# A change to a kernel

A Trainium2 kernel in raw Bass for eight cores. Each change is traced through the code before it is run; then its result is given, and at the end why.

## The inputs

From the reference program:

~~~python
D_MODEL = 1024
BATCH = 8
SEQ = 2048
DEPTH = 1
CTX_LEN = 256
GRID_W = 64
CHUNK = 64
EPS = 1e-6
RET_HEADS = 4
RET_DK = 256
RET_DV = 512
RET_QK = RET_HEADS * RET_DK
RET_V = RET_HEADS * RET_DV
ROPE_THETA = 10000.0
ROPE_FREQS = RET_DK // 4
SSD_INNER = 2 * D_MODEL
SSD_HEADDIM = 64
SSD_HEADS = SSD_INNER // SSD_HEADDIM
SSD_GROUPS = 8
SSD_HPG = SSD_HEADS // SSD_GROUPS
SSD_STATE = 128
SSD_BC = SSD_GROUPS * SSD_STATE
SSD_CONV_W = 5
SSD_CONV_DIM = SSD_INNER + 2 * SSD_BC
SSD_NORM_GROUP = SSD_INNER // SSD_GROUPS
N_BRANCH = 2
IN_SIZES = (RET_QK, RET_QK, RET_V, RET_V, SSD_INNER, SSD_CONV_DIM, 2 * SSD_HEADS, N_BRANCH * D_MODEL)
IN_OFFSETS = tuple(int(o) for o in np.cumsum(IN_SIZES)[:-1])
IN_DIM = int(sum(IN_SIZES))
def setup_inputs(seed: int = 0) -> dict:
    key = jax.random.key(seed)
    ks = jax.random.split(key, 20)
    nrm = lambda k, shape, scale: jax.random.normal(k, shape, jnp.float32) * scale
    x = nrm(ks[0], (BATCH, SEQ, D_MODEL), 1.0)
    c = nrm(ks[1], (BATCH, D_MODEL), 1.0)
    ctx = nrm(ks[2], (BATCH, CTX_LEN, D_MODEL), 1.0)
    c_ctx = nrm(ks[3], (D_MODEL,), 1.0)
    w_mod = nrm(ks[4], (DEPTH, D_MODEL, 3 * D_MODEL), 0.5 * D_MODEL ** -0.5)
    b_mod = nrm(ks[5], (DEPTH, 3 * D_MODEL), 0.02)
    norm_pre_w = 1.0 + nrm(ks[6], (DEPTH, D_MODEL), 0.02)
    norm_post_w = 1.0 + nrm(ks[7], (DEPTH, D_MODEL), 0.02)
    w_in = nrm(ks[8], (DEPTH, D_MODEL, IN_DIM), D_MODEL ** -0.5)
    gamma0 = 1.0 - 2.0 ** (-5.0 - np.arange(RET_HEADS))
    ret_decay = (jnp.asarray(np.log(gamma0 / (1.0 - gamma0)), jnp.float32)[None, None, :]
                 + nrm(ks[9], (DEPTH, 2, RET_HEADS), 0.1))
    ret_gn_w = 1.0 + nrm(ks[10], (DEPTH, RET_V), 0.02)
    ssd_conv_w = nrm(ks[11], (DEPTH, SSD_CONV_W, SSD_CONV_DIM), SSD_CONV_W ** -0.5)
    ssd_conv_b = nrm(ks[12], (DEPTH, SSD_CONV_DIM), 0.02)
    dt0 = jnp.exp(jax.random.uniform(ks[13], (DEPTH, 2, SSD_HEADS), jnp.float32,
                                     float(np.log(1e-3)), float(np.log(1e-1))))
    ssd_dt_bias = dt0 + jnp.log(-jnp.expm1(-dt0))
    ssd_a_log = jnp.log(jax.random.uniform(ks[14], (DEPTH, 2, SSD_HEADS), jnp.float32, 1.0, 16.0))
    ssd_D = 1.0 + nrm(ks[15], (DEPTH, SSD_HEADS), 0.1)
    ssd_norm_w = 1.0 + nrm(ks[16], (DEPTH, SSD_INNER), 0.02)
    w_ret_o = nrm(ks[17], (DEPTH, RET_V, D_MODEL), RET_V ** -0.5)
    w_ssd_o = nrm(ks[18], (DEPTH, SSD_INNER, D_MODEL), SSD_INNER ** -0.5)
    w_out = nrm(ks[19], (DEPTH, D_MODEL, D_MODEL), D_MODEL ** -0.5)
    return {'x': x, 'c': c, 'ctx': ctx, 'c_ctx': c_ctx, 'w_mod': w_mod, 'b_mod': b_mod,
            'norm_pre_w': norm_pre_w, 'norm_post_w': norm_post_w, 'w_in': w_in,
            'ret_decay': ret_decay, 'ret_gn_w': ret_gn_w, 'ssd_conv_w': ssd_conv_w,
            'ssd_conv_b': ssd_conv_b, 'ssd_dt_bias': ssd_dt_bias, 'ssd_a_log': ssd_a_log,
            'ssd_D': ssd_D, 'ssd_norm_w': ssd_norm_w, 'w_ret_o': w_ret_o, 'w_ssd_o': w_ssd_o,
            'w_out': w_out}
~~~

## The kernel

This version passes the check below. Parts that the changes do not touch are left out, as marked.

~~~python
import numpy as np
import ml_dtypes
from contextlib import ExitStack
import concourse.bass as bass
import concourse.mybir as mybir
from concourse.bass_utils import run_bass_kernel_spmd
F32 = mybir.dt.float32
BF16 = mybir.dt.bfloat16
AF = mybir.ActivationFunctionType
ALU = mybir.AluOpType
EPS = 1e-6
NTOK = 2304
NCTX = 256
NLAT = 2048
V_NPW, V_BMOD, V_CONVW, V_CONVB, V_GNW, V_SNW, NV = 0, 8, 32, 192, 224, 240, 256
R_NPOST, R_BG, R_D, R_DTB, R_ALOG, R_RDEC, NR = 0, 1024, 2048, 2080, 2144, 2208, 2216
RS = 2048
C_TRI, C_L, C_ONES, NC_SSD = 0, 256, 512, 640
class Counts:
    def __init__(self, nc, stack, table):
# ... lines 21 to 27 stand in the diff
        name = self.AGAIN.get(name, name)
        if name not in self.sems:
            self.sems[name] = self.stack.enter_context(self.nc.semaphore("s_" + name))
            self.n[name] = 0
        return self.sems[name], name
    def step(self, name, *key):
        s, b = self.base(name)
        self.n[b] += 1
        self.seen[(name,) + key] = (name, self.n[b])
        return s, 1
    def dma(self, name, *key):
        s, b = self.base(name)
        self.n[b] += 16
        self.seen[(name,) + key] = (name, self.n[b])
        return s, 16
    def at(self, name, *key):
        return self.sem(name), self.table.get((name,) + key, (name, 1))[1]
    def slot(self, name, slot, *key):
        s, b = self.base(name + str(slot))
        self.n[b] += 16
        self.seen[(name,) + key] = (name + str(slot), self.n[b])
        return s, 16
    def landed(self, name, *key):
        got = self.table.get((name,) + key, (name + "0", 1))
        return self.sem(got[0]), got[1]
def emit_program(table):
    nc = bass.Bass("TRN2", target_bir_lowering=False)
    def din(name, shape, dt=F32):
        return nc.dram_tensor(name, list(shape), dt, kind="ExternalInput").ap()
    x_d = din("x", [NLAT, 1024])
    ctx_d = din("ctx", [NCTX, 1024])
    cct_d = din("cct", [128, 16])
    w_mod_d = din("w_mod", [1024, 3072])
    w_in_d = din("w_in", [1024, 14400])
    w_ret_o_d = din("w_ret_o", [2048, 1024])
    w_ssd_o_d = din("w_ssd_o", [2048, 1024])
    w_out_d = din("w_out", [1024, 1024])
    vecs_d = din("vecs", [128, NV])
    rows_d = din("rows", [1, NR])
    identb_d = din("identb", [128, 128], BF16)
    ropet_d = din("ropet", [128, 2 * NLAT])
    dlt_d = din("dlt", [128, 512])
    io_d = din("io", [128, 512])
    erc_d = din("erc", [47, 4096], BF16)
    ko_d = din("ko", [128, 4])
    ssdc_d = din("ssdc", [128, NC_SSD])
    negm_d = din("negm", [128, 1024], BF16)
    identf_d = din("identf", [128, 128])
    out_d = nc.dram_tensor("out", [NLAT, 1024], F32, kind="ExternalOutput").ap()
    gt_d = nc.dram_tensor("gt_scr", [1, 1024], F32, kind="Internal").ap()
    EC_d = nc.dram_tensor("ec_scr", [8, 16, 2, 4, 128], F32, kind="Internal").ap()
    XA_d = nc.dram_tensor("xa_scr", [3, 64, NLAT], BF16, kind="Internal").ap()
    YA_d = nc.dram_tensor("ya_scr", [3, 64, NLAT], BF16, kind="Internal").ap()
    yrT_d = nc.dram_tensor("yrT_scr", [2048, NLAT], BF16, kind="Internal").ap()
    ysT_d = nc.dram_tensor("ysT_scr", [2048, NLAT], BF16, kind="Internal").ap()
    w_in_v = w_in_d.rearrange("(kc p) n -> p kc n", p=128)
    w_mod_v = w_mod_d.rearrange("(kc p) n -> p kc n", p=128)
    pe, dve, act, pool, sp = nc.tensor, nc.vector, nc.scalar, nc.gpsimd, nc.sync
    engines = (("pe", pe), ("dve", dve), ("act", act), ("pool", pool), ("sp", sp))
    with ExitStack() as st:
        ct = Counts(nc, st, table)
        uid = [0]
        def sb(name, shape, dt, stack=st):
            uid[0] += 1
            return stack.enter_context(nc.sbuf_tensor("s%d_%s" % (uid[0], name), list(shape), dt))
        ps_all = st.enter_context(nc.psum_tensor("ps_all", [128, 4096], F32))
        def bank(i, n=1):
            return ps_all[:, i * 512:(i + n) * 512]
        def join(label):
            for name, e in engines:
                if name != "sp":
# ... lines 99 to 111 left out
        shf = sb("shf", [128, 8, 2], F32)
# ... lines 113 to 116 left out
        def stage_h(ph):
            wst = [sb("wst0_%d" % i, [128, 8, 256], F32, ph) for i in range(2)]
            rowsb = sb("rowsb", [128, 2048], F32, ph)
            Gt = sb("Gt0", [128, 1024], F32, ph)
            cct = sb("cct", [128, 8, 2], F32, ph)
            scc = sb("scc", [128, 8, 2], F32, ph)
            sccrep = sb("sccrep", [128, 8, 128], F32, ph)
            modv = sb("modv", [128, 24, 2], F32, ph)
# ... lines 125 to 132 left out
            def on_sp():
# ... lines 134 to 138 left out
                for u in range(12):
                    if u >= 2:
                        sp.wait_ge(*ct.at("modmm", u - 2))
                    sp.dma_start(out=wst[u % 2][:], in_=w_mod_v[:, :, u * 256:(u + 1) * 256]).then_inc(*ct.slot("wmod", u % 2, u))
                for t in range(18):
                    src = ctx_d[t * 128:(t + 1) * 128, :] if t < 2 else x_d[(t - 2) * 128:(t - 1) * 128, :]
                    if t >= 3:
                        sp.wait_ge(*ct.at("xb", t - 3))
                    sp.dma_start(out=xt[t % 3][:], in_=src).then_inc(*ct.slot("xin", t % 3, t))
                sp.wait_ge(*ct.at("gt", 1))
                sp.dma_start(out=gt_d[:, :], in_=Gt[0:1, :]).then_inc(*ct.dma("gtst", 0))
                for j in range(2):
                    sp.dma_start(out=ropet[:, j, :], in_=ropet_d[:, j * NLAT:(j + 1) * NLAT]).then_inc(*ct.dma("ropet", j))
            def on_pe():
                pe.wait_ge(*ct.at("sccrep", 0))
                for u in range(12):
                    pe.wait_ge(*ct.landed("wmod", u))
# ... lines 156 to 160 left out
                    if u >= 8:
                        for kc in range(8):
                            ins = pe.matmul(ps_gate[:, (u - 8) * 256:(u - 7) * 256], lhsT=sccrep[:, kc, :], rhs=wst[u % 2][:, kc, :],
# ... lines 164 to 172 left out
            def on_act():
# ... lines 174 to 179 left out
                for t in range(18):
                    act.wait_ge(*ct.landed("xin", t))
# ... lines 182 to 186 left out
            def on_dve():
                dve.wait_ge(*ct.at("scc", 0))
                dve.tensor_copy(out=sccrep[:], in_=scc[:, :, 0:1].broadcast_to([128, 8, 128])).then_inc(*ct.step("sccrep", 0))
                dve.wait_ge(*ct.at("nlg", 1))
                dve.tensor_scalar(out=lg[:], in0=nlg[:], scalar1=-1.0, scalar2=None, op0=ALU.mult)
                dve.wait_ge(*ct.at("aexp", 0))
                dve.tensor_scalar(out=Aneg[:], in0=Aneg[:], scalar1=-1.0, scalar2=None, op0=ALU.mult)
                dve.wait_ge(*ct.at("modmm", 11))
                dve.tensor_tensor(out=modv[:], in0=ps_mod.rearrange("p (a b) -> p a b", b=2),
                                  in1=vecs[:, V_BMOD:V_BMOD + 24].unsqueeze(2).broadcast_to([128, 24, 2]), op=ALU.add).then_inc(*ct.step("modv", 0))
                dve.tensor_tensor(out=Gt[:], in0=ps_gate, in1=rowsb[:, 1024:2048], op=ALU.add).then_inc(*ct.step("gt", 0))
                dve.wait_ge(*ct.at("modv", 0))
                dve.scalar_tensor_tensor(out=sc1[:], in0=modv[:, 8:16, :], scalar=1.0,
                                         in1=vecs[:, V_NPW:V_NPW + 8].unsqueeze(2).broadcast_to([128, 8, 2]),
                                         op0=ALU.add, op1=ALU.mult)
                dve.tensor_copy(out=shf[:], in_=modv[:, 0:8, :]).then_inc(*ct.step("shf", 0))
                dve.wait_ge(*ct.at("gt", 0))
                dve.tensor_tensor(out=Gt[:], in0=Gt[:], in1=rowsb[:, 0:1024], op=ALU.mult).then_inc(*ct.step("gt", 1))
                dve.wait_ge(*ct.at("shf", 0))
                for t in range(18):
# ... lines 207 to 212 left out
                    dve.tensor_scalar(out=xb[t % 2][:], in0=xt[t % 3][:], scalar1=rs[:, t:t + 1], scalar2=None, op0=ALU.mult).then_inc(*ct.step("xb", t))
                    dve.wait_ge(*ct.at("xtr", t))
                    for kc in range(8):
                        ins = dve.tensor_scalar(out=hT[:, kc, t * 128:(t + 1) * 128], in0=pst[t % 2][:, kc * 128:(kc + 1) * 128],
                                                scalar1=sc1[:, kc, which:which + 1], scalar2=shf[:, kc, which:which + 1], op0=ALU.mult, op1=ALU.add)
                    ins.then_inc(*ct.step("hT", t))
            def on_pool():
                pool.wait_ge(*ct.at("xb", 8))
                for u in range(4):
                    c0 = (1024, 0, 2048, 4096)[u]
                    pool.dma_start(out=wR[u][:], in_=w_in_v[:, :, c0:c0 + (256 if u < 2 else 512)]).then_inc(*ct.slot("wr", u, 0, u))
# ... lines 224 to 228 left out
        def stage_r(ph):
# ... lines 230 to 278 left out
            def on_sp():
# ... lines 280 to 282 left out
                for h in range(4):
                    for c in range(8):
# ... lines 285 to 287 left out
                        sp.dma_start(out=dst, in_=yT[n % 2][:]).then_inc(*ct.slot("yst", n % 2, n))
                sp.wait_ge(*ct.landed("yst", 30))
                sp.wait_ge(*ct.landed("yst", 31))
            def on_pe():
# ... lines 292 to 296 left out
                def k_context(h):
                    ps = begin(("kc", h))
                    pe.wait_ge(*ct.landed("wr", h, 0))
# ... lines 300 to 304 left out
                def kq(kind, h, b):
                    if kind == "q":
                        pe.wait_ge(*ct.landed("wr", h, 1))
# ... lines 308 to 316 left out
                def vg(kind, h, t):
# ... lines 318 to 320 left out
                    if t == 0:
                        pe.wait_ge(*ct.landed("wr", h, 2 if kind == "v" else 3))
# ... lines 323 to 411 left out
                for h in range(4):
                    k_transposes(h, 0)
                    for s in range(9):
                        if s < 8:
                            if s == 0:
                                pe.wait_ge(*ct.landed("wr", h, 1))
# ... lines 418 to 537 left out
            def on_dve():
                def mask(h):
                    dve.wait_ge(*ct.at("t1", h))
                    dve.scalar_tensor_tensor(out=Th[h % 2][:], in0=dlt[:], scalar=nlg[:, h:h + 1], in1=Th[h % 2][:],
                                             op0=ALU.mult, op1=ALU.max).then_inc(*ct.step("mx", h))
                def rope(kind, h, b, t):
# ... lines 544 to 548 left out
                    for j in range(2):
                        tab = ropet[:, j, tok(b)]
                        if kind == "k":
                            ins = dve.tensor_tensor(out=rt[n % 2][:, 2 * t + j, :], in0=ubank(u), in1=tab, op=ALU.mult)
                        else:
                            ins = dve.scalar_tensor_tensor(out=rt[n % 2][:, 2 * t + j, :], in0=ubank(u), scalar=1.0 / 16.0, in1=tab, op0=ALU.mult, op1=ALU.mult)
                        ins.then_inc(*ct.step("rm", kind, h, b, 2 * t + j))
                def back_update(h, s):
# ... lines 557 to 562 left out
                    else:
                        dve.wait_ge(*ct.at("Sb", h, s - 1))
                        dve.scalar_tensor_tensor(out=S32[:], in0=S32[:], scalar=g256[:, 4 + h:5 + h], in1=bank(b0, 2), op0=ALU.mult, op1=ALU.add).then_inc(*ct.step("sbu", h, s))
                def fwd_update(h, c):
# ... lines 567 to 570 left out
                    else:
                        dve.wait_ge(*ct.at("Sf", h, c))
                        dve.scalar_tensor_tensor(out=S32[:], in0=S32[:], scalar=g256[:, h:h + 1], in1=bank(2, 2), op0=ALU.mult, op1=ALU.add).then_inc(*ct.step("sfu", h, c))
                def masked(h, c):
# ... lines 575 to 581 left out
                    dve.tensor_tensor(out=Mr[c % 2][:].rearrange("p a b -> p (a b)"), in0=bank(4), in1=Th[h % 2][:], op=ALU.mult).then_inc(*ct.step("M", h, c))
                def scaled_q(h, c):
# ... lines 584 to 591 left out
                    dve.tensor_tensor(out=Qs[c % 2][:], in0=QT[:, :, c * 256:(c + 1) * 256].unsqueeze(1).broadcast_to([128, 2, 2, 256]),
                                      in1=rfb[h % 2][:].unsqueeze(2).broadcast_to([128, 2, 2, 256]), op=ALU.mult).then_inc(*ct.step("Qs", h, c))
                def y_out(h, c, it):
                    n = h * 8 + c
                    dve.wait_ge(*ct.at("ytr", h, c, it))
                    if it == 0 and n >= 2:
                        dve.wait_ge(*ct.landed("yst", n - 2))
# ... lines 599 to 607 left out
                for h in range(4):
# ... lines 609 to 615 left out
                    for c in range(8):
# ... lines 617 to 631 left out
                        dve.scalar_tensor_tensor(out=nmr[c % 2][:], in0=mv[c % 2][:, :, 0], scalar=-1.0, in1=rstd[c % 2][:],
                                                 op0=ALU.mult, op1=ALU.mult).then_inc(*ct.step("nmr", h, c))
# ... lines 634 to 641 left out
            def on_pool():
                def weights(h, u):
# ... lines 644 to 646 left out
                    pool.dma_start(out=wR[u][:], in_=w_in_v[:, :, c0:c0 + (256 if u < 2 else 512)]).then_inc(*ct.slot("wr", u, h, u))
                def rope_sums(kind, h, b):
# ... lines 649 to 653 left out
                    pool.tensor_tensor(out=dst[:, 1, t0:t0 + 512], in0=rt[n % 2][:, 1, :], in1=rt[n % 2][:, 2, :], op=ALU.add).then_inc(*ct.step("rsum", kind, h, b, 1))
# ... lines 655 to 660 left out
                for h in range(4):
# ... lines 662 to 665 left out
                    for c in range(8):
# ... lines 667 to 669 left out
                        pool.tensor_scalar(out=rstd[c % 2][:], in0=mv[c % 2][:, :, 1], scalar1=EPS, scalar2=None, op0=ALU.add).then_inc(*ct.step("veps", h, c))
                        pool.wait_ge(*ct.at("veps", h, c))
                        pool.tensor_tensor(out=rstd[c % 2][:], in0=rstd[c % 2][:], in1=mhalf[:], op=ALU.pow).then_inc(*ct.step("rstd", h, c))
                        for it in range(2):
# ... lines 674 to 679 left out
                            pool.tensor_tensor(out=yg[it][:], in0=yn[it][:], in1=Gs[(2 * c + it) % 4][:], op=ALU.mult).then_inc(*ct.step("yg", h, c, it))
# ... lines 681 to 698 left out
        def stage_p(ph):
# ... lines 700 to 737 left out
            def on_pe():
                pe.wait_ge(*ct.landed("wdt", 0))
# ... lines 740 to 765 left out
            def on_act():
# ... lines 767 to 786 left out
                for s in (1, 2):
                    act.wait_ge(*ct.at("res", "A", s))
                    act.activation(out=spA[s][:], in_=rA[:], func=AF.Copy).then_inc(*ct.step("spl", "A", s))
                    act.wait_ge(*ct.at("res", "Y", s))
                    act.activation(out=spY[s][:], in_=rY[:], func=AF.Copy).then_inc(*ct.step("spl", "Y", s))
            def on_dve():
                for b, (t0, t1) in enumerate(((0, 8), (8, 16), (16, 18))):
                    dve.wait_ge(*ct.at("dtmm", t1 - 1))
                    dve.tensor_tensor(out=xd[:, t0:t1, :], in0=bank(b)[:, 0:(t1 - t0) * 64].rearrange("p (a b) -> p a b", b=64),
                                      in1=rowss[:, R_DTB - RS:R_DTB - RS + 64].unsqueeze(1).broadcast_to([128, t1 - t0, 64]), op=ALU.add).then_inc(*ct.step("xdt", b))
                dve.wait_ge(*ct.at("xdt", 2))
                dve.scalar_tensor_tensor(out=ee[:].rearrange(flat), in0=xd[:].rearrange(flat), scalar=-1.0, in1=xd[:].rearrange(flat),
                                         op0=ALU.mult, op1=ALU.min).then_inc(*ct.step("nab", 0))
                dve.wait_ge(*ct.at("sp2", 0))
                dve.scalar_tensor_tensor(out=dt[:].rearrange(flat), in0=xd[:].rearrange(flat), scalar=0.0, in1=ee[:].rearrange(flat),
                                         op0=ALU.max, op1=ALU.add).then_inc(*ct.step("dts", 0))
                dve.wait_ge(*ct.at("dts", 0))
                dve.tensor_tensor(out=aa[:], in0=dt[:], in1=Aneg[:].unsqueeze(1).broadcast_to([128, 18, 64]), op=ALU.mult).then_inc(*ct.step("aa", 0))
                dve.tensor_scalar(out=lnd[:].rearrange(flat), in0=dt[:].rearrange(flat), scalar1=1e-37, scalar2=None, op0=ALU.max).then_inc(*ct.step("lnd", 0))
                for d in range(2):
                    dve.wait_ge(*ct.at("wrx", d, 1))
                    dve.tensor_tensor(out=wall[:, d, :, :], in0=wr[:, d, :, :], in1=dt[:, :, d * 32:(d + 1) * 32], op=ALU.mult)
# ... lines 809 to 817 left out
                for s in (1, 2):
                    dve.wait_ge(*ct.at("spl", "A", s - 1))
                    if s == 2:
                        dve.wait_ge(*ct.at("res", "A", 1))
                    dve.tensor_tensor(out=rA[:], in0=(AT if s == 1 else rA)[:], in1=spA[s - 1][:], op=ALU.subtract).then_inc(*ct.step("res", "A", s))
                    dve.wait_ge(*ct.at("spl", "Y", s - 1))
                    if s == 2:
                        dve.wait_ge(*ct.at("res", "Y", 1))
                    dve.tensor_tensor(out=rY[:], in0=(YT if s == 1 else rY)[:], in1=spY[s - 1][:], op=ALU.subtract).then_inc(*ct.step("res", "Y", s))
            def on_pool():
                pool.dma_start(out=wdt[:], in_=w_in_v[:, :, 12288:12352]).then_inc(*ct.slot("wdt", 0, 0))
# ... lines 829 to 835 left out
        def stage_s(ph):
# ... lines 837 to 902 left out
            def on_sp():
                def quad(m):
# ... lines 905 to 907 left out
                    for d in range(2):
                        r0 = d * 32 + g * 4
                        sp.dma_start(out=ER[32 * d:32 * d + 3, m % 2, :, :], in_=XA_d[:, r0:r0 + 4, q * 512:(q + 1) * 512]).then_inc(*ct.slot("erow", m % 2, m, "x", d))
                        for s in range(3):
                            sp.dma_start(out=EL[32 * d + 3 + 4 * s:32 * d + 7 + 4 * s, m % 2, :], in_=YA_d[s, r0:r0 + 4, q * 512:(q + 1) * 512]).then_inc(*ct.slot("erow", m % 2, m, s, d))
                def ec_load(n):
                    if n >= 2:
                        sp.wait_ge(*ct.at("Cs", (n - 2) // 16, (n - 2) % 16))
                    sp.dma_start(out=ecb[n % 2][:].rearrange("p d r i -> p (d r i)"),
                                 in_=EC_d[n // 16, n % 16, :, :, :].rearrange("(o d) r i -> o (d r i)", o=1).partition_broadcast(128)).then_inc(*ct.slot("ecl", n % 2, n))
                def y_store(g, p):
                    n = g * 8 + p
                    sp.wait_ge(*ct.at("fin", g, p))
                    sp.dma_start(out=ysT_d[g * 256:(g + 1) * 256, p * 256:(p + 1) * 256].rearrange("(fc p) t -> p fc t", p=128), in_=ysT[n % 2][:]).then_inc(*ct.slot("ysd", n % 2, n))
# ... lines 922 to 941 left out
                for n in (62, 63):
                    sp.wait_ge(*ct.landed("ysd", n))
            def on_pe():
# ... lines 945 to 949 left out
                def project(u):
# ... lines 951 to 953 left out
                    if b == 0:
                        pe.wait_ge(*ct.landed("ws", g, k))
# ... lines 956 to 958 left out
                def z_unit(u):
                    ps = begin(u)
                    g, blk, fc = u[1:]
                    if blk == 0 and fc == 0:
                        pe.wait_ge(*ct.landed("ws", g, 4))
# ... lines 964 to 966 left out
                def exponents(g, c):
                    m = g * 4 + c // 4
                    for d in range(2):
# ... lines 970 to 973 left out
                        if c % 4 == 0 and d == 0:
                            pe.wait_ge(*ct.landed("erow", m, 2, 1))
# ... lines 976 to 1180 left out
            def on_dve():
                def tap(g, k, kk):
                    wk = vecs[:, V_CONVW + kk * 32 + chan(g, k):V_CONVW + kk * 32 + chan(g, k) + 1]
                    u = 0 if k < 3 else 260
                    if kk == 0:
# ... lines 1186 to 1190 left out
                        dve.tensor_scalar(out=acc[:, u:2308], in0=raw[k % 2][:, u:2308], scalar1=wk, scalar2=None, op0=ALU.mult).then_inc(*ct.step("tap", g, k, 0))
                    else:
                        dve.wait_ge(*ct.at("tap", g, k, kk - 1))
                        dve.scalar_tensor_tensor(out=acc[:, u:2308], in0=raw[k % 2][:, u + kk:2308 + kk], scalar=wk, in1=acc[:, u:2308],
                                                 op0=ALU.mult, op1=ALU.add).then_inc(*ct.step("tap", g, k, kk))
                def masked(g, c):
# ... lines 1197 to 1202 left out
                    dve.tensor_tensor(out=Ms[c % 2][:].rearrange("p d r i -> p (d r) i"), in0=bank(4 + c % 2)[:, 0:128].unsqueeze(1).broadcast_to([128, 8, 128]),
                                      in1=Dec[c % 2][:].rearrange("p d (r i) -> p (d r) i", r=4), op=ALU.mult).then_inc(*ct.step("Ms", g, c))
                def gated(g, p):
# ... lines 1206 to 1213 left out
                    dve.tensor_tensor(out=e2[p % 2][:], in0=bank(2 + p % 2).rearrange("p (q t) -> p q t", q=2), in1=szT[:, :, p * 256:(p + 1) * 256], op=ALU.mult).then_inc(*ct.step("zm", g, p))
                def finish(g, p):
                    n = g * 8 + p
                    dve.wait_ge(*ct.at("rb", g, p))
                    if n >= 2:
                        dve.wait_ge(*ct.landed("ysd", n - 2))
                    dve.tensor_tensor(out=ysT[n % 2][:], in0=e2[p % 2][:], in1=rb[p % 2][:].unsqueeze(1).broadcast_to([128, 2, 256]), op=ALU.mult).then_inc(*ct.step("fin", g, p))
                def chain(g, s):
# ... lines 1222 to 1230 left out
                    dve.tensor_tensor(out=T32[:].rearrange("p d (r q) -> p d r q", q=64), in0=S32[(s - 1) % 2][:].rearrange("p d (r q) -> p d r q", q=64),
                                      in1=ET[:, s, :, g * 4:(g + 1) * 4].unsqueeze(3).broadcast_to([128, 2, 4, 64]), op=ALU.mult).then_inc(*ct.step("smul", g, s))
                    dve.wait_ge(*ct.at("smul", g, s))
                    dve.wait_ge(*ct.at("smm", g, s))
                    dve.tensor_tensor(out=S32[s % 2][:].rearrange("p d q -> p (d q)"), in0=T32[:].rearrange("p d q -> p (d q)"), in1=bank(s % 2), op=ALU.add).then_inc(*ct.step("sadd", g, s))
# ... lines 1236 to 1256 left out
            def on_pool():
                def weights(g, k):
# ... lines 1259 to 1262 left out
                    c0 = 8192 + chan(g, k) * 128 if k < 4 else 6144 + g * 256
                    pool.dma_start(out=(wx[k] if k < 4 else wz)[:], in_=w_in_v[:, :, c0:c0 + (128 if k < 4 else 256)]).then_inc(*ct.slot("ws", k, g, k))
                def scaled_c(g, c):
                    n = g * 16 + c
                    pool.wait_ge(*ct.landed("ecl", n))
                    if c >= 2:
                        pool.wait_ge(*ct.at("ymm", g, c - 2))
                    elif g > 0:
                        pool.wait_ge(*ct.at("ymm", g - 1, 14 + c))
                    if c == 0:
                        pool.wait_ge(*ct.at("conv", g, 3))
                    u0 = ytok(2 + c)
                    pool.tensor_tensor(out=Cs[c % 2][:].rearrange("p d r i -> p (d r) i"), in0=CT[:, u0:u0 + 128].unsqueeze(1).broadcast_to([128, 8, 128]),
                                       in1=ecb[n % 2][:].rearrange("p d r i -> p (d r) i"), op=ALU.mult).then_inc(*ct.step("Cs", g, c))
                def skip_weights(g):
                    if g > 0:
                        pool.wait_ge(*ct.at("ymm", g - 1, 15))
                        pool.wait_ge(*ct.at("Scopy", g - 1, 16))
                    else:
                        pool.wait_ge(*ct.at("sconst", 2))
                    dDt = S32[1][:].rearrange("p d (r i) -> p (d r) i", i=128)
                    pool.tensor_tensor(out=dDt, in0=identf[:].unsqueeze(1).broadcast_to([128, 4, 128]),
                                       in1=rowss[:, R_D - RS + g * 4:R_D - RS + g * 4 + 4].unsqueeze(2).broadcast_to([128, 4, 128]), op=ALU.mult).then_inc(*ct.step("dDx", g, 0))
                    pool.wait_ge(*ct.at("dDx", g, 0))
                    pool.tensor_copy(out=dD[:, 0, :, :], in_=dDt).then_inc(*ct.step("dDx", g, 1))
                    pool.wait_ge(*ct.at("dDx", g, 1))
                    pool.tensor_tensor(out=dD[:, 1, :, :], in0=dDt, in1=dD[:, 0, :, :], op=ALU.subtract).then_inc(*ct.step("dD", g))
                def weighted_x(g, s):
                    if s >= 4:
                        pool.wait_ge(*ct.at("smm", g, s - 4))
                    f, b = s, bwd_tiles[s]
                    for t in (f, b):
                        pool.wait_ge(*ct.at("xbev", g, max(i for i, pr in enumerate(pairs) if t in pr)))
                    for d, t in ((0, f), (1, b)):
                        ins = pool.tensor_tensor(out=xw[s % 4][:, d, :].rearrange("p (r q) -> p r q", q=64), in0=XB[:, t, 0:256].rearrange("p (r q) -> p r q", q=64),
                                                 in1=wall[:, d, t, g * 4:(g + 1) * 4].unsqueeze(2).broadcast_to([128, 4, 64]), op=ALU.mult)
                    ins.then_inc(*ct.step("xw", g, s))
                for k in (0, 1, 4, 2, 3):
                    weights(0, k)
                pool.memset(EL[:], 1.0).then_inc(*ct.step("el1", 0))
                pool.memset(onesb[:], 1.0)
                pool.memset(epsc[:], EPS).then_inc(*ct.step("epsc", 0))
                for rv in raw:
                    for (p0, p1) in ((0, 2), (258, 262), (2310, 2312)):
                        ins = pool.memset(rv[:, p0:p1], 0.0)
                ins.then_inc(*ct.step("pad", 0))
                for G in range(-1, 8):
                    for c in range(16):
                        if G >= 0 and c < 15:
                            scaled_c(G, c + 1)
                        if c % 4 == 1:
                            weights(G + 2, c // 4)
                        if c == 2 and G >= 0:
                            weights(G + 1, 4)
                    if G == 7:
                        break
                    skip_weights(G + 1)
                    for s in range(17):
                        weighted_x(G + 1, s)
                    scaled_c(G + 1, 0)
            on_sp()
            on_pe()
            on_act()
            on_dve()
            on_pool()
        def stage_o(ph):
            mT = sb("mT", [128, 8, NLAT], BF16, ph)
            yB = sb("yB", [128, 4, 16, 512], BF16, ph)
            wo = [sb("wo%d" % i, [128, 16, 256], BF16, ph) for i in range(2)]
            wg = [sb("wg%d" % i, [128, 8, 256], BF16, ph) for i in range(2)]
            wf = sb("wf", [128, 8, 1024], BF16, ph)
# ... lines 1334 to 1341 stand in the diff
            def unit(n, tb, f):
                return n * 8 + tb * 2 + f
            def on_sp():
                def y_load(br, tb):
                    if br == 1:
                        sp.wait_ge(*ct.at("oo", unit(3, tb, 1)))
                    sp.dma_start(out=yB[:, tb, :, :], in_=(yrT_d if br == 0 else ysT_d)[:, tb * 512:(tb + 1) * 512].rearrange("(kc p) t -> p kc t", p=128)).then_inc(*ct.slot("yb", tb, br, tb))
                def w_stage(n, q):
                    i = n * 8 + q
                    if i >= 2:
                        sp.wait_ge(*ct.at("wcast", i - 2))
                    src = (w_ret_o_d if n < 4 else w_ssd_o_d).rearrange("(kc p) n -> p kc n", p=128)[:, q * 2:q * 2 + 2, (n % 4) * 256:(n % 4 + 1) * 256]
                    sp.dma_start(out=wst[i % 2][:], in_=src).then_inc(*ct.slot("wst", i % 2, i))
                y_load(0, 0)
                for q in range(8):
                    w_stage(0, q)
                for tb in range(1, 4):
                    y_load(0, tb)
                sp.wait_ge(*ct.at("gtst", 0))
                sp.dma_start(out=Gt[:], in_=gt_d[0:1, :].partition_broadcast(128)).then_inc(*ct.dma("gtl", 0))
                for n in range(1, 5):
                    for q in range(8):
                        w_stage(n, q)
                for tb in range(4):
                    y_load(1, tb)
                for n in range(5, 8):
# ... lines 1368 to 1382 stand in the diff
                    for tb in range(4):
                        for f in range(2):
                            u = unit(n, tb, f)
                            if u >= 2:
                                pe.wait_ge(*ct.at("om", u - 2))
                            if tb == 0 and f == 0:
                                pe.wait_ge(*ct.landed("wgl", n))
                            for kc in range(8):
                                ins = pe.matmul(bank(2 + u % 2), lhsT=wg[n % 2][:, kc, f * 128:(f + 1) * 128], rhs=hT[:, kc, 256 + tb * 512:256 + (tb + 1) * 512],
                                                start=(kc == 0), stop=(kc == 7))
                            ins.then_inc(*ct.step("og", u))
                            if tb == 0 and f == 0:
                                pe.wait_ge(*ct.at("wcast", n * 8 + 7))
                            if n % 4 == 0 and f == 0:
                                pe.wait_ge(*ct.landed("yb", n // 4, tb))
                            for kc in range(16):
                                ins = pe.matmul(bank(u % 2), lhsT=wo[n % 2][:, kc, f * 128:(f + 1) * 128], rhs=yB[:, tb, kc, :], start=(kc == 0), stop=(kc == 15))
                            ins.then_inc(*ct.step("oo", u))
                pe.wait_ge(*ct.landed("wfl", 0))
                for t in range(16):
                    po = bank(4 + 2 * (t % 2), 2)
                    if t % 4 == 0:
                        pe.wait_ge(*ct.at("madd", unit(7, t // 4, 1)))
                    if t >= 2:
                        pe.wait_ge(*ct.at("scl", t - 2))
                    for half in range(2):
                        for kc in range(8):
                            ins = pe.matmul(po[:, half * 512:(half + 1) * 512], lhsT=mT[:, kc, t * 128:(t + 1) * 128], rhs=wf[:, kc, half * 512:(half + 1) * 512],
                                            start=(kc == 0), stop=(kc == 7))
                    ins.then_inc(*ct.step("of_mm", t))
            def on_act():
                def weights(n, q):
                    i = n * 8 + q
                    act.wait_ge(*ct.landed("wst", i))
                    if q == 0 and n >= 2:
                        act.wait_ge(*ct.at("oo", unit(n - 2, 3, 1)))
                    fac = V_GNW if n < 4 else V_SNW
                    for j in range(2):
                        kc = q * 2 + j
                        ins = act.activation(out=wo[n % 2][:, kc, :], in_=wst[i % 2][:, j, :], func=AF.Identity,
                                             scale=vecs[:, fac + kc:fac + kc + 1])
                    ins.then_inc(*ct.step("wcast", i))
                for q in range(8):
                    weights(0, q)
                for n in range(8):
                    for tb in range(4):
                        for f in range(2):
                            u = unit(n, tb, f)
                            act.wait_ge(*ct.at("og", u))
                            if u >= 2:
                                act.wait_ge(*ct.at("om", u - 2))
                            act.activation(out=sg[u % 2][:], in_=bank(2 + u % 2), func=AF.Sigmoid).then_inc(*ct.step("sg", u))
                        if n < 7 and tb < 2:
                            for q in range(4 * tb, 4 * tb + 4):
                                weights(n + 1, q)
                for t in range(16):
                    po = bank(4 + 2 * (t % 2), 2)
                    act.wait_ge(*ct.at("of_mm", t))
                    if t > 0:
                        act.wait_ge(*ct.at("frc", t - 1))
                    for half in range(2):
                        if t + half > 0:
                            act.wait_ge(*ct.at("fsq", t - (half == 0), 1 - half))
                        act.activation(out=junk[:], in_=po[:, half * 512:(half + 1) * 512], func=AF.Square, accum_out=ssf[:, half:half + 1]).then_inc(*ct.step("fsq", t, half))
                    act.wait_ge(*ct.at("fsum", t))
                    act.activation(out=ssf[:, 3:4], in_=ssf[:, 2:3], func=AF.Sqrt, scale=1.0 / 1024.0, bias=EPS).then_inc(*ct.step("frt", t))
            def on_dve():
                for n in range(8):
                    for tb in range(4):
                        for f in range(2):
                            u = unit(n, tb, f)
                            dve.wait_ge(*ct.at("oo", u))
                            dve.wait_ge(*ct.at("sg", u))
                            if n < 4:
                                dve.tensor_tensor(out=mT[:, n * 2 + f, tb * 512:(tb + 1) * 512], in0=bank(u % 2), in1=sg[u % 2][:], op=ALU.mult).then_inc(*ct.step("om", u))
                            else:
                                if u >= 34:
                                    dve.wait_ge(*ct.at("madd", u - 2))
                                dve.tensor_tensor(out=tm[u % 2][:], in0=bank(u % 2), in1=sg[u % 2][:], op=ALU.mult).then_inc(*ct.step("om", u))
                dve.wait_ge(*ct.at("gtl", 0))
                for t in range(16):
                    po = bank(4 + 2 * (t % 2), 2)
                    dve.wait_ge(*ct.at("fsq", t, 1))
                    if t > 0:
                        dve.wait_ge(*ct.at("frt", t - 1))
                    dve.tensor_tensor(out=ssf[:, 2:3], in0=ssf[:, 0:1], in1=ssf[:, 1:2], op=ALU.add).then_inc(*ct.step("fsum", t))
                    dve.wait_ge(*ct.at("frt", t))
                    if t > 0:
# ... lines 1471 to 1479 stand in the diff
                        pool.wait_ge(*ct.at("og", unit(n - 2, 3, 1)))
                    c0 = 12352 + n * 256
                    pool.dma_start(out=wg[n % 2][:], in_=w_in_v[:, :, c0:c0 + 256]).then_inc(*ct.slot("wgl", n % 2, n))
                for n in range(2):
                    gate_weights(n)
                for n in range(8):
                    if n >= 4:
                        for tb in range(4):
                            for f in range(2):
                                u = unit(n, tb, f)
                                mdst = mT[:, (n - 4) * 2 + f, tb * 512:(tb + 1) * 512]
                                pool.wait_ge(*ct.at("om", u))
                                pool.tensor_tensor(out=mdst, in0=mdst, in1=tm[u % 2][:], op=ALU.add).then_inc(*ct.step("madd", u))
                    if n + 2 < 8:
                        gate_weights(n + 2)
# ... lines 1495 to 1503 stand in the diff
            on_dve()
            on_pool()
        for label, stage in enumerate((stage_h, stage_r, stage_p, stage_s, stage_o)):
            with ExitStack() as ph:
                stage(ph)
            if stage is stage_r:
                early.close()
                mid = ExitStack()
                ET = sb("ET", [128, 17, 2, 32], F32, mid)
                wall = sb("wall", [128, 2, 18, 32], F32, mid)
            if stage is stage_s:
                mid.close()
            join(label)
        return nc, ct.seen
def build_program():
    table = emit_program({})[1]
    return emit_program(table)[0]
def host_constants():
    bf = ml_dtypes.bfloat16
    identb = np.eye(128, dtype=np.float32).astype(bf)
    inv_freq = (10000.0 ** (-np.arange(64, dtype=np.float32) / 64.0)).astype(np.float32)
    tok = np.arange(NLAT)
    ang = np.concatenate([(tok // 64).astype(np.float32)[None, :] * inv_freq[:, None], (tok % 64).astype(np.float32)[None, :] * inv_freq[:, None]], axis=0).astype(np.float32)
    ropet = np.concatenate([np.cos(ang), np.sin(ang)], axis=1).astype(np.float32)
    j = np.arange(128, dtype=np.float32)[:, None]
    i2 = np.arange(256, dtype=np.float32)[None, :]
    dlt = np.concatenate([i2 - j, i2 - j - 128.0], axis=1).astype(np.float32)
    io = np.repeat(np.concatenate([i2 + 1.0, 256.0 - i2], axis=1), 128, axis=0).astype(np.float32)
    ko = np.concatenate([255.0 - j, 127.0 - j, j, j + 128.0], axis=1).astype(np.float32)
    k = np.arange(128)[:, None]
    i = np.arange(128)[None, :]
    tri = np.stack([(k <= i), (k >= i)], axis=1).astype(np.float32).reshape(128, 256)
    L = np.stack([(k > i), (k < i)], axis=1).astype(np.float32).reshape(128, 256)
    ones = np.ones((128, 128), np.float32)
    ssdc = np.concatenate([tri, L, ones], axis=1).astype(np.float32)
    NEG = -30000.0
    negm = np.stack([np.where(i >= k, 0.0, NEG), np.where(i < k, 0.0, NEG)], axis=1)
    negm = np.repeat(negm[:, :, None, :], 4, axis=2).reshape(128, 1024).astype(np.float32).astype(bf)
    erc = np.zeros((47, 2, 4, 512), np.float32)
    for d in range(2):
        for s in range(3):
            for r in range(4):
                erc[32 * d + 3 + 4 * s + r, :, r, :] = 1.0
    erc = erc.reshape(47, 4096).astype(bf)
    return dict(identb=identb, erc=erc, ropet=ropet, dlt=dlt, io=io, ko=ko, ssdc=ssdc, negm=negm,
                identf=np.eye(128, dtype=np.float32))
def host_inputs(inputs):
    f = np.float32
    col = lambda v: np.ascontiguousarray(np.asarray(v, f).reshape(-1, 128).T)
    conv_w = np.asarray(inputs["ssd_conv_w"][0], f)
    vecs = np.concatenate([
        col(inputs["norm_pre_w"][0]), col(inputs["b_mod"][0]),
        np.concatenate([col(conv_w[kk]) for kk in range(5)], axis=1),
        col(inputs["ssd_conv_b"][0]), col(inputs["ret_gn_w"][0]), col(inputs["ssd_norm_w"][0])], axis=1).astype(f)
    assert vecs.shape == (128, NV)
    rows = np.concatenate([
        np.asarray(inputs["norm_post_w"][0], f), np.asarray(inputs["b_mod"][0], f)[2048:3072],
        np.asarray(inputs["ssd_D"][0], f), np.asarray(inputs["ssd_dt_bias"][0], f).reshape(-1),
        np.asarray(inputs["ssd_a_log"][0], f).reshape(-1), np.asarray(inputs["ret_decay"][0], f).reshape(-1)])[None, :].astype(f)
    assert rows.shape == (1, NR)
    perm = np.concatenate([np.arange(64), np.arange(128, 192), np.arange(64, 128), np.arange(192, 256)])
    qk = (np.arange(8)[:, None] * 256 + perm[None, :]).reshape(-1)
    w_in = np.array(inputs["w_in"][0], f)
    w_in[:, :2048] = w_in[:, qk]
    shared = dict(
        w_mod=np.ascontiguousarray(inputs["w_mod"][0], f), w_in=w_in,
        w_ret_o=np.ascontiguousarray(inputs["w_ret_o"][0], f), w_ssd_o=np.ascontiguousarray(inputs["w_ssd_o"][0], f),
        w_out=np.ascontiguousarray(inputs["w_out"][0], f), vecs=vecs, rows=rows)
    shared.update(host_constants())
    maps = []
    for b in range(8):
        cc = np.stack([np.asarray(inputs["c"][b], f), np.asarray(inputs["c_ctx"], f)], axis=1)
# ... lines 1576 to 1580 left out
def kernel(**inputs):
    maps = host_inputs(inputs)
    nc = build_program()
    res = run_bass_kernel_spmd(nc, maps, core_ids=list(range(8)))
    return np.stack([np.asarray(r["out"], np.float32) for r in res.results], axis=0)
~~~

## The check

Each version is built for the chip and then run in the instruction-level simulator with its race detector on. The run must end, and the outputs must be finite and agree with the reference within bounds. A version can fail by a data race, a semaphore race, a deadlock, NaN or inf, wrong values, a read of memory that it has not written, or a refusal by the build. The simulator fills memory that was never written with NaN and refuses most reads of bytes that still belong to an earlier tile.

## Change 1, to the kernel above

~~~diff
--- before.py
+++ after.py
@@ -21,7 +21,8 @@
         self.nc, self.stack, self.table = nc, stack, table
         self.sems, self.n, self.seen = {}, {}, {}
     AGAIN = {"oo": "xtr", "om": "hT", "og": "modmm", "sg": "xsq", "wcast": "xrt", "madd": "xb", "fsq": "xrc", "fsum": "scc", "frt": "nlg", "frc": "aexp",
-             "scl": "modv", "res": "shf", "of_mm": "sccrep", "xf0": "xin0", "xf1": "xin1", "of0": "wmod0", "of1": "wmod1", "wst0": "xin2"}
+             "scl": "modv", "res": "shf", "of_mm": "sccrep", "xf0": "xin0", "xf1": "xin1", "of0": "wmod0", "of1": "wmod1", "wst0": "xin2",
+             "xf2": "erow0", "xf3": "erow1", "of2": "ecl0", "of3": "ecl1"}
     def sem(self, name):
         return self.base(name)[0]
     def base(self, name):
@@ -1334,8 +1335,8 @@
             wst = [sb("wst%d" % i, [128, 2, 256], F32, ph) for i in range(2)]
             sg = [sb("sg%d" % i, [128, 512], F32, ph) for i in range(2)]
             tm = [sb("tm%d" % i, [128, 512], F32, ph) for i in range(2)]
-            xF = [sb("xF%d" % i, [128, 1024], F32, ph) for i in range(2)]
-            oF = [sb("oF%d" % i, [128, 1024], F32, ph) for i in range(2)]
+            xF = [yB[:, tb, :, :].rearrange("p a b -> p (a b)").bitcast(F32)[:, i * 1024:(i + 1) * 1024] for tb in range(4) for i in range(4)]
+            oF = [sb("oF%d" % i, [128, 1024], F32, ph) for i in range(4)]
             junk = sb("junkF", [128, 512], BF16, ph)
             Gt = sb("Gt", [128, 1024], F32, ph)
             ssf = sb("ssf", [128, 4], F32, ph)
@@ -1368,15 +1369,13 @@
                     for q in range(8):
                         w_stage(n, q)
                 for t in range(16):
-                    if t >= 2:
-                        sp.wait_ge(*ct.at("res", t - 2))
-                    sp.dma_start(out=xF[t % 2][:], in_=x_d[t * 128:(t + 1) * 128, :]).then_inc(*ct.slot("xf", t % 2, t))
-                    if t >= 1:
-                        sp.wait_ge(*ct.at("res", t - 1))
-                        sp.dma_start(out=out_d[(t - 1) * 128:t * 128, :], in_=oF[(t - 1) % 2][:]).then_inc(*ct.slot("of", (t - 1) % 2, t - 1))
-                sp.wait_ge(*ct.at("res", 15))
-                sp.dma_start(out=out_d[1920:2048, :], in_=oF[1][:]).then_inc(*ct.slot("of", 1, 15))
-                for t in (14, 15):
+                    if t % 4 == 0:
+                        sp.wait_ge(*ct.at("oo", unit(7, t // 4, 1)))
+                    sp.dma_start(out=xF[t], in_=x_d[t * 128:(t + 1) * 128, :]).then_inc(*ct.slot("xf", t // 4, t))
+                for t in range(16):
+                    sp.wait_ge(*ct.at("res", t))
+                    sp.dma_start(out=out_d[t * 128:(t + 1) * 128, :], in_=oF[t % 4][:]).then_inc(*ct.slot("of", t % 4, t))
+                for t in range(12, 16):
                     sp.wait_ge(*ct.landed("of", t))
             def on_pe():
                 for n in range(8):
@@ -1471,9 +1470,9 @@
                         dve.wait_ge(*ct.at("scl", t - 1))
                     dve.reciprocal(out=ssf[:, 3:4], in_=ssf[:, 3:4]).then_inc(*ct.step("frc", t))
                     dve.wait_ge(*ct.at("frc", t))
-                    if t >= 2:
-                        dve.wait_ge(*ct.landed("of", t - 2))
-                    dve.scalar_tensor_tensor(out=oF[t % 2][:], in0=po, scalar=ssf[:, 3:4], in1=Gt[:], op0=ALU.mult, op1=ALU.mult).then_inc(*ct.step("scl", t))
+                    if t >= 4:
+                        dve.wait_ge(*ct.landed("of", t - 4))
+                    dve.scalar_tensor_tensor(out=oF[t % 4][:], in0=po, scalar=ssf[:, 3:4], in1=Gt[:], op0=ALU.mult, op1=ALU.mult).then_inc(*ct.step("scl", t))
             def on_pool():
                 def gate_weights(n):
                     if n >= 2:
@@ -1495,9 +1494,9 @@
                     if n == 1:
                         pool.dma_start(out=wf[:], in_=w_out_d.rearrange("(kc p) n -> p kc n", p=128)).then_inc(*ct.slot("wfl", 0, 0))
                 for t in range(16):
-                    pool.wait_ge(*ct.landed("xf", t))
+                    pool.wait_ge(*ct.landed("xf", t // 4 * 4 + 3))
                     pool.wait_ge(*ct.at("scl", t))
-                    pool.tensor_tensor(out=oF[t % 2][:], in0=oF[t % 2][:], in1=xF[t % 2][:], op=ALU.add).then_inc(*ct.step("res", t))
+                    pool.tensor_tensor(out=oF[t % 4][:], in0=oF[t % 4][:], in1=xF[t], op=ALU.add).then_inc(*ct.step("res", t))
             on_sp()
             on_pe()
             on_act()
~~~

### Trace

1. The diff, hunk by hunk.
- `AGAIN` gains `xf2`→`erow0`, `xf3`→`erow1`, `of2`→`ecl0`, `of3`→`ecl1`.
- `xF` changes from two own buffers to sixteen F32 views of `yB`. `oF` grows from two buffers to four.
- The SP tail issues all sixteen `xf` loads first, on slot `t // 4`, with a wait on `oo` at every fourth. Sixteen `of` stores follow on slot `t % 4`, then four final waits.
- DVE waits for store `t - 4` and writes `oF[t % 4]`.
- Pool waits for `landed("xf", t // 4 * 4 + 3)` and adds `xF[t]` into `oF[t % 4]`.

2. Names and counts. `slot("xf", 2, t)` calls `base("xf2")`, which looks up `AGAIN` once and returns `erow0`. It stores `("xf2", n["erow0"])`, and `landed` calls `sem("xf2")`, which reaches the same semaphore. Does the wait value include the history? Yes, because `n` is kept per base name and is never cleared in the printed code. For `erow0`, stage S runs 16 even values of m with 8 DMAs each, giving 16 × 8 × 16 = 2048. Loads 8 to 11 then bring it to 2112. `ecl0` takes 64 loads, giving 1024, and stores 2, 6, 10, 14 raise it to 1088. The first emission pass uses the default `("xf0", 1)`, which only names an existing semaphore. The lookup is consistent.

3. Can an old wait on a borrowed semaphore be met by a new increment, or the reverse? PE waits for `landed("erow", m, 2, 1)`. In `quad` the last DMA traced for each m is d=1, s=2, so that wait asks for the whole count of its m, including m=30 and m=31. The first new increment, from load 8 (slot 2), is issued after SP waits for `oo` of unit(7,2,1)=61, which PE produces after its stage S work. For `ecl`, Pool's `scaled_c` waits for each n through 127. Store 2 is issued only after Pool's own `res` 2, later on Pool's queue. The old increments have all been consumed before the new ones start. `join` is partly left out, but these chains do not need it.

4. Four loads share one semaphore while in flight. The Trainium skill's page on DMA bandwidth and descriptors warns that a wait for an earlier DMA can be met by early engine completions of a later one. Does any wait ask for a partial sum? With B the prior count, loads 0 to 3 end at B+16, B+32, B+48, B+64. Pool at t=0 waits for index 3, so for B+64; t=1, 2, 3 ask for the same. At t=9 the index is 11, the last of slot 2. At t=15 it is 15. No other printed wait names `xf`. B+64 is the sum of everything issued on that semaphore, so it cannot be reached until all sixteen shares of all four loads have posted. Partial sums are never tested, which removes the hazard.

5. The views. `yB[:, tb, :, :]` is [128,16,512] BF16, flattened to [128,8192], or 16384 bytes per partition. The F32 view has 4096 elements. Slices i=0..3 take 1024 each, or 4096 bytes. The comprehension has tb outer and i inner, so index t is (t//4, t%4): t=0 is (0,0), t=6 is (1,2), t=15 is (3,3), ending at 3 × 16384 + 16384 = 65536, exactly the tensor's end. The flatten is contiguous inside a partition and dim 0 still steps one row, as an operand's partitions require. Offsets are multiples of 4096 bytes, so element alignment depends only on the allocation base. Both the load and Pool's add use F32, so no DMA cast arises on SP. The body of `bitcast` on an access pattern is not printed; last dimension 8192 BF16 divides evenly into F32.

6. Is any part of `yB[:, tb]` still being read when a load lands there? The last readers are PE's `matmul(bank(u % 2), ..., rhs=yB[:, tb, kc, :])` for n=7, f=0 and f=1. SP waits at t=0 for unit(7,0,1)=57, at t=4 for 59, at t=8 for 61, at t=12 for 63. Each increment sits on the kc=15 matmul of f=1. The Trainium skill states for TensorE that matmuls start and complete in program order, so f=0 and all kc have also read. Loads 1 to 3 follow the same wait on SP's instruction stream. Each load stays in its own tb quarter, so quarter 1, still in use at value 57, is untouched.

7. What about the earlier DMA write to the same bytes, `y_load(1, tb)`? PE waits for `landed("yb", 1, tb)` at n=4, f=0. Unit 57 comes after that on PE, so the write has landed before `oo` 57 appears. Could PE need `yB` again? The `of_mm` loop reads `mT` and `wf` only. Both directions are ordered.

8. `oF` over four buffers. At t=0..3 DVE writes fresh buffers with no store wait. At t=4 it waits for `landed("of", 0)` and writes `oF[0]`. Store 0 was issued after `res` 0, so Pool's read and write are done too. At t=9 it waits for store 5 on `oF[1]`; at t=15, for store 11 on `oF[3]`. Pool waits for `scl` t before reading `oF`, and SP waits for `res` t before storing. Each `of` slot has at most one store in flight, because store t needs `res` t, which needs `scl` t, which needs store t-4 landed.

9. Does moving all loads ahead of the stores close a waiting cycle? Load 12 needs `oo` 63. That needs `om` 61, gate weights and `wcast`, whose staging DMAs SP issued earlier. None needs a store or `res`. Meanwhile the tail cannot start before all PE units anyway, since PE reaches `of_mm` after unit 63. DVE may finish `scl` 0 to 3 before SP turns to stores; at t=4 it waits for store 0, which needs `res` 0, which needs load 3. SP reaches store 0 without waiting for DVE. PE's `scl` t-2 wait, ACT's `frc` wait and the remaining stores then advance. No cycle appears.

10. Removed waits: `res` t-2 guarded reuse of the two old `xF` buffers. Now every t has its own bytes, so nothing is reused. The old `res` t-1 and `res` 15 waits become `res` t before each store. The final waits for 12, 13, 14, 15 cover all four slots, with totals that include every earlier store.

11. Space and operand rules. Two 4096-byte `xF` tensors go and two 4096-byte `oF` tensors come, so the stage is unchanged in bytes. Pool reads SBUF only, with both inputs from partition 0. All borrowed semaphores (`erow`, `ecl`, `wmod`, `xin`) are incremented by SP DMAs in steps of 16, as before.

12. Weighing. No printed line gives a fault. The riskiest access is the load into `yB` bytes that PE has just used, closed by `sp.wait_ge(*ct.at("oo", unit(7, t // 4, 1)))`. The shared load semaphore comes next, closed by waiting for index `t // 4 * 4 + 3`. What remains is the builder's acceptance of the bitcast view and the left-out `join`. The forecast is a pass.

Verdict before the run: it passes the check (chance of passing: 92 in 100).

### Result

The version passed the check. It also gave the right result on a Trainium2 chip.

## Why change 1 passed

A near version failed with a semaphore race:

~~~text
SemaphoreRace: Pool (I-24529) waits for semaphore $104 s_xin0 >= 112, which can be met by SP (I-21623) (incremented it to 112) and also by SP (I-21638) (incremented it to 160): on hardware the wait may pass after either.
~~~

From that version to this one:

~~~diff
--- before.py
+++ after.py
@@ -1372,5 +1372,5 @@
                     if t % 4 == 0:
                         sp.wait_ge(*ct.at("oo", unit(7, t // 4, 1)))
-                    sp.dma_start(out=xF[t], in_=x_d[t * 128:(t + 1) * 128, :]).then_inc(*ct.slot("xf", t % 4, t))
+                    sp.dma_start(out=xF[t], in_=x_d[t * 128:(t + 1) * 128, :]).then_inc(*ct.slot("xf", t // 4, t))
                 for t in range(16):
                     sp.wait_ge(*ct.at("res", t))
@@ -1495,5 +1495,5 @@
                         pool.dma_start(out=wf[:], in_=w_out_d.rearrange("(kc p) n -> p kc n", p=128)).then_inc(*ct.slot("wfl", 0, 0))
                 for t in range(16):
-                    pool.wait_ge(*ct.landed("xf", t))
+                    pool.wait_ge(*ct.landed("xf", t // 4 * 4 + 3))
                     pool.wait_ge(*ct.at("scl", t))
                     pool.tensor_tensor(out=oF[t % 4][:], in0=oF[t % 4][:], in1=xF[t], op=ALU.add).then_inc(*ct.step("res", t))
~~~

The easiest place to break is the count Pool uses before it reads `xF[t]`, because no load waits for an earlier one to land.

In the near version `ct.slot("xf", t % 4, t)` put loads 0, 4, 8 and 12 on `s_xin0`. Stage H had left it at 6 × 16 = 96, so the four loads raised it to 112, 128, 144 and 160. Pool's `landed("xf", t)` at t=0 asked for 112. The message names exactly this: the wait for 112 can be met by the increment to 112 and by the one to 160. SP's `oo` waits between groups order PE's reads of `yB`; they do not wait for load 0.

Here `ct.slot("xf", t // 4, t)` puts loads 0 to 3 on `s_xin0`. `pool.wait_ge(*ct.landed("xf", t // 4 * 4 + 3))` asks for 160, the whole sum, so every share of all four must have posted.

The rule comes from the message and from the Trainium skill's page on DMA bandwidth and descriptors: with several DMAs in flight on one semaphore, only the full total proves that the data landed. In the kernel before the change, SP's wait for `res` t-2 kept one load in flight per slot.

The near version on a chip: not run.

The trace in hindsight. The forecast was right. Step 9's "without waiting for DVE" holds only for DVE's final loop: the `oo` 63 that SP awaits at load 12 rests, as the same step says, on DVE's `om` 61. Step 4 decided it: loads 0 to 3 end at B+64, and Pool asks for B+64 at t=0, 1, 2 and 3; with B = 96 that is 160. Steps 6 and 7 closed the reuse of `yB` with units 57, 59, 61 and 63, which recount correctly.

The result settles that the builder accepts the `bitcast` view, left open in steps 5 and 12. The counts 2048 and 1024 in step 2 assume that the call sites of `quad` and `ec_load`, which are left out, run once for each m and n. The left-out `join` was named and not relied on.

To carry over. When a change issues several DMAs ahead on one semaphore, check that every wait on it asks for the total of all those that may be in flight together, not for one member's count.
